# A change to a kernel

A Trainium2 kernel in raw Bass. Each change is traced through the code before it is run; then its result is given, and at the end why.

## The inputs

From the reference program:

~~~python
D_MODEL = 1024
BATCH = 1
SEQ = 256
DEPTH = 1
N_HEADS = 8
HEAD_DIM = D_MODEL // (2 * N_HEADS)
V_DIM = 2 * HEAD_DIM
ATT_QK_WIDTH = N_HEADS * 2 * HEAD_DIM
ATT_V_WIDTH = N_HEADS * V_DIM
ROPE_DIM = HEAD_DIM // 4
ROPE_THETA = 500000.0
Q_BLOCK = 128
POOL_WINDOWS = (2, 4, 8, 16)
N_POOL_GROUPS = 4
POOL_GROUP_IN = 128
POOL_WIDTH = N_POOL_GROUPS * POOL_GROUP_IN
POOL_GROUP_OUT = D_MODEL // N_POOL_GROUPS
N_BRANCHES = 2
D_FF = 4 * D_MODEL
IN_WIDTH = 2 * ATT_QK_WIDTH + ATT_V_WIDTH + POOL_WIDTH + N_BRANCHES * D_MODEL
RMS_EPS = 1e-6
MEM_LEN = 256
HEAD_DIM_2 = 64
NSA_HEADS = D_MODEL // 128
NSA_KV_HEADS = NSA_HEADS // 4
NSA_GROUP = NSA_HEADS // NSA_KV_HEADS
NSA_WIDTH = NSA_HEADS * HEAD_DIM_2
NSA_KV_WIDTH = NSA_KV_HEADS * HEAD_DIM_2
CMP_BLOCK = 32
CMP_STRIDE = 16
CMP_HIDDEN = 2 * HEAD_DIM_2
SLC_BLOCK = 64
N_SELECT = 8
WINDOW = 256
NSA_QBLOCK = SLC_BLOCK
GLA_HEADS = 4
GLA_DK = 64
GLA_DV = 128
GLA_KEY_WIDTH = GLA_HEADS * GLA_DK
GLA_GATE_RANK = 16
def setup_inputs(seed=0):
    out = dict(first_inputs(seed))
    for name, value in second_inputs(seed + 1).items():
        if name != "x":
            out[name + "_2"] = value
    return out
def setup_inputs(seed=0):
    import zlib
    import numpy as np
    out = dict(_drawn_inputs(seed))
    spreads = {}
    factors = {'lam_k1': 3.466,
     'lam_q2': 3.657,
     'subln_g': 5.096,
     'norm_mlp_g': 2.691,
     'ln_mix_g_2': 3.661,
     'nsa_gate_b_2': 5.892,
     'cmp_pos_k_2': 8.0,
     'gla_b_alpha_2': 3.26,
     'gla_norm_g_2': 8.0,
     'ln_x_g_2': 8.0,
     'ln_mem_g_2': 8.0,
     'ln_ffn_g_2': 13.692,
     'conv_b_2': 18.196,
     'ln_final_g_2': 7.948,
     'cmp_pos_v_2': 3.666}
    for name, (base, spread) in spreads.items():
        noise = np.random.default_rng([zlib.crc32(name.encode()), seed]).standard_normal(out[name].shape)
        drawn = base * np.exp(spread * noise) if base else spread * noise
        out[name] = __import__('jax').numpy.asarray(drawn.astype(out[name].dtype))
    for name, factor in factors.items():
        out[name] = (out[name] * factor).astype(out[name].dtype)
    return out
~~~

## The kernel

This version passes the check below. Parts that the changes do not touch are left out, as marked.

~~~python
import math
from contextlib import ExitStack
import numpy as np
import concourse.bass as bass
from concourse import mybir
F32 = mybir.dt.float32
I32 = mybir.dt.int32
ALU = mybir.AluOpType
ACT = mybir.ActivationFunctionType
AX = mybir.AxisListType.X
EPS = 1e-6
F32R = mybir.dt.float32r
NLOW = 4
NHIGH = 4
UNIT = 2048
ROPE_THETA = 500000.0
TWO_PI = 2.0 * math.pi
C1 = 6.28125
C2 = float(np.float32(np.round((TWO_PI - C1) * 2 ** 21) / 2 ** 21))
C3 = float(np.float32(TWO_PI - C1 - C2))
# ... lines 21 to 28 stand in the diff
_at = 0
for _name, _width in (("ident", 128), ("cm", 256), ("dist", 384), ("cdist", 30), ("cmask", 30), ("up", 128),
                      ("un", 128), ("reset", 256), ("freq", 8)):
    CONST[_name] = (_at, _width)
    _at += _width
NCONST = _at
NPOOL = 1536
def shape_constants():
    c = np.zeros((128, NCONST + NPOOL), np.float32)
# ... lines 38 to 55 left out
    put("reset", np.broadcast_to((np.arange(256) % 64 != 0), (128, 256)))
    put("freq", np.broadcast_to(np.float32(ROPE_THETA) ** (-np.arange(0, 16, 2, dtype=np.float32) / 16), (128, 8)))
    pool = np.zeros((128, 4, 3, 128), np.float64)
    for g, w in enumerate((2, 4, 8, 16)):
        for n, (so, to) in enumerate(((0, 0), (0, 128), (128, 128))):
# ... lines 61 to 64 left out
class Tok:
    def __init__(self, eng=None, sem=None, val=None):
        self.eng, self.sem, self.val, self.sig = eng, sem, val, False
class Prog:
    def __init__(self, nc, ctx):
# ... lines 70 to 72 left out
        self.sem = {e: ctx.enter_context(nc.semaphore("s_" + e)) for e in self.q}
# ... lines 74 to 78 left out
    def dma(self, eng, fns, after, sem):
        for fn in fns:
            self.dmas[sem] = self.dmas.get(sem, 0) + 16
            self.q[eng].append((fn, tuple(after), None, sem))
        return Tok(sem=sem, val=self.dmas[sem])
    def emit(self):
        for q in self.q.values():
            for _, after, _, _ in q:
                for t in after:
                    if t.sem is None:
# ... lines 89 to 96 left out
        def run(name):
            def body(eng):
                seen = {}
                for fn, after, t, dsem in self.q[name]:
                    need = {}
                    for a in after:
                        s = a.sem if a.sem is not None else self.sem[a.eng]
# ... lines 104 to 113 left out
                    elif t.sig:
                        ins.then_inc(self.sem[name], 1)
# ... lines 116 to 124 left out
        self.free = []
# ... lines 126 to 144 left out
    def take(self):
        b = self.b[self.n % len(self.b)]
        self.n += 1
        return b
def two_blocks(nc, A, out):
    ctx = ExitStack()
    with ctx:
        P = Prog(nc, ctx)
        def sb(name, *shape, dt=F32):
            return ctx.enter_context(nc.sbuf_tensor(name, list(shape), dt))
        def sem(name):
            return ctx.enter_context(nc.semaphore(name))
        def mm(o, l, r, start, stop, after=()):
            return P.put("pe", lambda: nc.tensor.matmul(o, l, r, start=start, stop=stop,
                                                        skip_group_check=True), after)
        def tr(o, i, after=()):
            n = i.shape[0]
            return P.put("pe", lambda: nc.tensor.transpose(o, i, ident[0:n, 0:n]), after)
        def act(o, i, f, after=(), bias=0.0, scale=1.0, acc=None):
# ... lines 164 to 166 left out
        def tt(o, a, b, op, after=()):
            return P.put("dve", lambda: nc.vector.tensor_tensor(o, a, b, op), after)
        def gtt(o, a, b, op, after=()):
# ... lines 170 to 174 left out
        def stt(o, a, s, b, op0, op1, after=()):
            return P.put("dve", lambda: nc.vector.scalar_tensor_tensor(o, a, s, b, op0, op1), after)
        def cp(o, a, after=()):
            return P.put("dve", lambda: nc.vector.tensor_copy(o, a), after)
        def acp(o, a, after=()):
            return act(o, a, ACT.Copy, after)
        def rmax(o, a, after=()):
            return P.put("dve", lambda: nc.vector.reduce_max(o, a, AX), after)
        def rsum(o, a, after=()):
            return P.put("dve", lambda: nc.vector.reduce_sum(o, a, AX), after)
        def recip(o, a, after=()):
            return P.put("dve", lambda: nc.vector.reciprocal(o, a), after)
        def load(eng, name, *pairs, after=()):
            e = {"sp": nc.sync, "act": nc.scalar, "pool": nc.gpsimd}[eng]
            return P.dma(eng, [(lambda d=d, s=s: e.dma_start(d, s)) for d, s in pairs], after, sem("l_" + name))
# ... lines 190 to 198 left out
        X = sb("X", 128, 2, 1024)
# ... lines 200 to 202 left out
        HT = Split(HTh[:], HTl[:], HTf[:])
# ... lines 204 to 206 left out
        psc = grow
        subg = sb("subg", 128, 128)
        glag = sb("glag", 128, 128)
        gateb = sb("gateb", 128, 24)
        lamv = sb("lamv", 128, 4, 64)
        wpool = sb("wpool", 128, 4, 256)
        walp = sb("walp", 16, 256)
        w2 = sb("w2", 128, 3, 64)
        VR = sb("VR", 128, 2, 128)
        VC = sb("VC", 128, 2, 88)
        posi = sb("posi", 128, 2, dt=I32)
# ... lines 218 to 238 left out
        PS = ctx.enter_context(nc.psum_tensor("PS", [128, 8, 512], F32))
        big = Banks([PS[:, i, :] for i in range(4)])
        scb = Banks([])
        scb.half = [Bank(PS[:, 4, :]), Bank(PS[:, 5, :])]
        scb.b = [Pair(scb.half, PS[:, 4:6, :])]
        tpb = Banks([PS[:, 6, :]])
        ob = Banks([PS[:, 7, :]])
        small = Banks([])
        small.b = [tpb.b[0], ob.b[0]]
        plan = []
        def v3(ap, K, n):
            return ap[:, 0:K * n].rearrange("p (k n) -> p k n", k=K)
        def block_of(w, k0, K, c0, n):
            return w[128 * k0:128 * (k0 + K), c0:c0 + n].rearrange("(k p) n -> p k n", p=128)
        def planned(key, w, k0, K, c0, n):
            plan.append((key, K, n, [(lambda a: v3(a, K, n), block_of(w, k0, K, c0, n))]))
        def plan_wide(key, w, c0, n=1024):
            for c in range(c0, c0 + n, 512):
                for k0 in range(0, w.shape[0] // 128, 4):
                    planned(key, w, k0, 4, c, 512)
        def plan_tall(key, w, c0, n):
            for c in range(c0, c0 + n, 256):
                planned(key, w, 0, 8, c, 256)
        def plan_rows(key, w):
            for k0 in range(0, w.shape[0] // 128, 2):
                planned(key, w, k0, 2, 0, 1024)
        w1, w2_ = A["w_in"][0], A["w_in_2"][0]
# ... lines 266 to 271 left out
        plan_wide("out", A["w_out"][0], 0)
        plan_tall("up", A["w_up"][0], 0, 4096)
        plan_rows("down", A["w_down"][0])
        plan_tall("kx", A["w_xkv_2"][0], 0, 512)
        plan_wide("vx", A["w_xkv_2"][0], 512, 512)
# ... lines 277 to 284 left out
        plan.append(("small", 8, 40, [(lambda a: v3(a, 8, 40)[:, :, 0:24], block_of(w2_, 0, 8, 1280, 24)),
                                      (lambda a: v3(a, 8, 40)[:, :, 24:40], block_of(w2_, 0, 8, 2840, 16))]))
        planned("w1k", A["cmp_w1_k_2"][0], 0, 16, 0, 128)
        planned("qkb", w2_, 0, 8, 1304, 256)
        planned("w1v", A["cmp_w1_v_2"][0], 0, 16, 0, 128)
        planned("qkb", w2_, 0, 8, 1560, 256)
        plan_wide("vb", w2_, 1816, 512)
        plan_wide("rb", w2_, 2328, 512)
        plan_tall("merge", w2_, 2856, 2048)
        for c in range(0, 1024, 512):
            planned("bn", A["w_branch_nsa_2"][0], 0, 4, c, 512)
            planned("bg", A["w_branch_gla_2"][0], 0, 4, c, 512)
        plan_wide("out2", A["w_out_2"][0], 0)
        plan_tall("xq", A["w_xq_2"][0], 0, 512)
        plan_wide("xo", A["w_xo_2"][0], 0)
        for j in range(11):
            planned("up2", A["w_up_2"][0], 0, 8, 256 * j, 256)
            planned("up2", A["w_up_2"][0], 0, 8, 2816 + 256 * j, 256)
        plan_rows("down2", A["w_down_2"][0])
        low_sem = [sem(f"low_s{i}") for i in range(NLOW)]
        loaded, ready, done = [], [], []
        state = {"ev": 0}
        def load_unit():
            m = len(loaded)
            key, K, n, pieces = plan[m]
            slot = low[m % NLOW][0]
            free = [done[m - NLOW]] if m >= NLOW else []
            loaded.append(P.dma("sp", [(lambda d=f(slot[:]), src=src: nc.sync.dma_start(d, src))
                                       for f, src in pieces], free, low_sem[m % NLOW]))
        def split_unit():
            m = len(ready)
            key, K, n, _ = plan[m]
            f, r = low[m % NLOW]
            h = high[m % NHIGH]
            free = [done[m - NHIGH]] if m >= NHIGH else []
# ... lines 320 to 326 stand in the diff
            m = len(done)
            while len(loaded) < min(len(plan), m + NLOW):
                load_unit()
            while upto is not None and len(ready) < min(len(plan), upto, m + NHIGH):
                split_unit()
        def take(key, skip=0):
            m = len(done) + skip
            assert plan[m][0] == key, (plan[m][0], key)
            while len(loaded) < min(len(plan), len(done) + NLOW):
                load_unit()
            while len(ready) < min(len(plan), m + 3, len(done) + NHIGH):
                split_unit()
            K, n = plan[m][1:3]
            return Split(v3(high[m % NHIGH][:], K, n), v3(low[m % NLOW][1][:], K, n),
                         v3(low[m % NLOW][0][:], K, n)), ready[m]
        def mm3(o, l, r, first, last, after=()):
            mm(o, l.hi, r.hi, first, False, after)
            mm(o, l.hi, r.lo, False, False)
            return mm(o, l.lo, r.hi, False, last)
        def split_psum(dst, src, after, free=()):
# ... lines 347 to 351 left out
        def evac(o, a, after, scale=None):
            state["ev"] ^= 1
            return acp(o, a, after) if state["ev"] else cp(o, a, after)
        def dep(after, k, i):
            return after(k, i) if callable(after) else after
        def wide(key, hT, after, fin, K=8, pool=None):
            bs = [(pool or big).take() for _ in range(2)]
            for k0 in range(0, K, 4):
                w, t = take(key)
                for i in range(2):
                    for k in range(4):
                        m = mm3(bs[i].ap, hT[:, k0 + k, i * 128:i * 128 + 128], w[:, k, :], k0 + k == 0,
                                k0 + k == K - 1, [*t, *dep(after, k0 + k, i), *(bs[i].free if k0 == 0 else [])])
                    if i == 1:
                        done.append(m)
                    if k0 == K - 4:
                        fin(i, bs[i], m)
                    yield
        def run_all(g):
            for _ in g:
                pass
        def turned(w, c, t, hT, o, b, K, after, n=256, width=128):
            for k in range(K):
                m = mm3(o, w[:, k, c:c + width], hT[:, k, 0:n], k == 0, k == K - 1,
                        [*t, *dep(after, k, None), *b.free])
            return m
        def tall(key, hT, after, fin, K=8, pool=None, nb=2):
            w, t = take(key)
            for m0 in range(0, nb, 2):
                b = (pool or big).take()
                for h in range(2):
                    m = turned(w, 128 * (m0 + h), t, hT, b.ap[:, 256 * h:256 * h + 256], b, K, after)
                    if h == 0:
                        yield
                if m0 + 2 >= nb:
                    done.append(m)
                fin(b, b.ap.rearrange("p (a n) -> p a n", a=2), m, m0)
                yield
        xd = A["x"][0].rearrange("(i p) d -> p i d", p=128)
        t_x0 = load("sp", "x0", (X[:, 0, :], xd[:, 0, :]))
        o_id = CONST["ident"][0]
        t_cst0 = load("act", "id", (cst[:, o_id:o_id + 128], A["shape_constants"][:, o_id:o_id + 128]))
        t_g0 = load("act", "g0", (VR[0:8, 0, :], A["norm_attn_g"][0].rearrange("(k p) -> k p", p=128)))
        t_x1_ = load("sp", "x1", (X[:, 1, :], xd[:, 1, :]))
        t_xi = [t_x0, t_x1_]
        load_unit()
        load_unit()
# ... lines 399 to 425 stand in the diff
        m1 = tr(b.ap[:, 0:8], VR[0:8, 0, :], [t_cst0, t_g0])
        t_vc0 = cp(VC[:, 0, 0:8], b.ap[:, 0:8], [m1])
        b.free = [t_vc0]
        def columns_of_rows():
            b = qbanks.take()
            tr(b.ap[:, 0:88], VR[0:88, 0, :], [t_vr, *b.free])
            m2 = tr(b.ap[:, 128:210], VR[0:82, 1, :])
            cp(VC[:, 0, 8:88], b.ap[:, 8:88], [m2])
            e = cp(VC[:, 1, 0:82], b.ap[:, 128:210])
            b.free = [e]
            return e
        G_ATT, G_MLP, G_MIX, G_X, G_MEM, G_FFN = (VC[:, 0, 8 * j:8 * j + 8] for j in range(6))
# ... lines 438 to 440 left out
        def rms_rows(x, i, xn, after, s0, junk=None, after2=()):
            a = act(xn if junk is None else junk, x, ACT.Square, [*after, *after2], acc=st[:, s0:s0 + 1])
            d = ts(st[:, s0 + 1:s0 + 2], st[:, s0:s0 + 1], 1.0 / 1024, EPS, ALU.mult, ALU.add, [a])
# ... lines 444 to 446 left out
        def turn(src, dst, n, i, gain, after, free, pool=None):
            out_t = []
            pool = pool or big
            for k0 in range(0, n, 4):
                b = pool.take()
                kk = min(4, n - k0)
                for k in range(kk):
                    m = tr(b.ap[:, 128 * k:128 * k + 128], src(k0 + k), [*after, *b.free, t_cst0] if k == 0 else [])
                v = b.ap[:, 0:128 * kk].rearrange("p (k n) -> p k n", k=kk)
                o = dst[:, k0:k0 + kk, i * 128:i * 128 + 128]
                if gain is not None:
                    e = tt(o.f, v, gain[:, k0:k0 + kk].unsqueeze(2).broadcast_to([128, kk, 128]), ALU.mult,
# ... lines 459 to 469 left out
        def norm_steps(x, halves, gain, dst, deps, free=(), nfree=()):
            P.put("act", lambda: nc.scalar.activation(eps[:, 1:2], eps[:, 0:1], ACT.Sqrt), [t_eps])
            for i in range(2):
# ... lines 473 to 476 left out
                d = ts(st[:, s0 + 2:s0 + 3], st[:, s0:s0 + 1], st[:, s0 + 1:s0 + 2], 1024.0 * EPS, ALU.add, ALU.add,
# ... lines 478 to 482 left out
                for k0 in (0, 4):
                    e = turn(lambda k: XN[:, i, 128 * (k + k0):128 * (k + k0) + 128], dst[:, k0:k0 + 4, :], 4, i,
                             gain[:, k0:k0 + 4], [d], free)
                    for k in range(k0, k0 + 4):
                        deps[i, k] = e
                    yield
        def norm_turn(x, halves, gain, dst, fill=None, ratio=1.0, **kw):
            deps = {}
            steps = norm_steps(x, halves, gain, dst, deps, **kw)
            weave(steps, fill if fill is not None else iter(()), ratio)
            return lambda k, i: deps[i, k] if i is not None else deps[0, k] + deps[1, k]
        def filler_part(g, n):
            for _ in range(n):
                next(g)
                yield
        def chain(*gens):
            for g in gens:
                yield from g
        def weave(main, fill, ratio, until=None):
            acc = 0.0
            for _ in main:
                if until is not None and until():
                    break
                acc += ratio
                while acc >= 1.0:
                    acc -= 1.0
                    next(fill, None)
            for _ in fill:
                pass
        Q = ar(0, 2, 1024)
        Kn = ar(2048, 2, 1024)
        QT = ar(4096, 8, 256)
        KT = ar(6144, 8, 256)
        V = ar(8192, 2, 1024)
        UP = ar(10240, 2, 512)
        DT = ar(11264, 4, 256)
# ... lines 519 to 531 stand in the diff
            t1, t2 = v[:, :, 0:8], v[:, :, 8:16]
            s = cs[:, i, 0, :].unsqueeze(1).broadcast_to([128, 16, 8])
            c = cs[:, i, 1, :].unsqueeze(1).broadcast_to([128, 16, 8])
            a = tt(rt[:, 0, 0], t1, s, ALU.mult, [*after, t_cs])
            b = tt(rt[:, 0, 1], t2, s, ALU.mult)
            c1 = tt(t1, t1, c, ALU.mult, [b])
            c2 = tt(t2, t2, c, ALU.mult)
            e1 = tt(t1, t1, rt[:, 0, 1], ALU.subtract, [c2])
            return [e1, tt(t2, t2, rt[:, 0, 0], ALU.add)]
        def project(key, dst, after, cc=0, K=8):
# ... lines 542 to 546 left out
            run_all(wide(key, HT, after, fin))
            return res
        def project_steps(key, dst, after, out_, n):
            for j in range(n):
# ... lines 551 to 555 left out
                yield from wide(key, HT, after, fin)
                out_.append(res)
        def rope_steps(buf, e, dst, out_):
            for i in range(2):
                r = rope(buf, i, [e[0][i], e[1][i]])
                yield
                out_.append(turn(lambda k: buf[:, i, 128 * k:128 * k + 128], dst, 8, i, None, r, [], pool=qbanks))
# ... lines 563 to 566 left out
        run_all(project_steps("q", Q, t_h, e_q, 2))
        t_vc = columns_of_rows()
        vc_ready.append(t_vc)
        d = cp(st[:, 8:10], posi[:], [t_pos, t_cst])
# ... lines 571 to 576 left out
        for j, sh in enumerate((0.0, 0.25)):
            a = ts(k[:, :, 8 * j:8 * j + 8], u[:, :, 8 * j:8 * j + 8], 1.0 / TWO_PI, sh, ALU.mult, ALU.add, after=[d])
        a = ts(k, k, MAGIC, -MAGIC, ALU.add, ALU.add, after=[a])
        a = stt(r, k, -C1, u, ALU.mult, ALU.add, after=[a])
        a = stt(r, k, -C2, r, ALU.mult, ALU.add, after=[a])
        d = stt(r, k, -C3, r, ALU.mult, ALU.add, after=[a])
        for j, add in enumerate((0.0, math.pi / 2)):
            a = ts(r[:, :, 8 * j:8 * j + 8], r[:, :, 8 * j:8 * j + 8], add, math.pi, ALU.add, ALU.min, after=[d])
# ... lines 585 to 588 left out
        d = tt(junk[:, 0, :], lamv[:, 0, :], lamv[:, 1, :], ALU.mult, [t_lam])
        d2 = tt(junk[:, 1, :], lamv[:, 2, :], lamv[:, 3, :], ALU.mult)
        d = rsum(lm[:, 0:2], junk[:, 0:2, :], [d2])
        a = act(lm[:, 2:4], lm[:, 0:2], ACT.Exp, [d])
        t_nlam = stt(lm[:, 4:5], lm[:, 3:4], -(0.8 - 0.6 * math.exp(0.0)), lm[:, 2:3], ALU.add, ALU.subtract, [a])
        nlam = lm[:, 4:5]
        weave(rope_steps(Q, e_q, QT, t_qT), project_steps("k", Kn, t_h, e_k, 2), 2.0)
        weave(rope_steps(Kn, e_k, KT, t_kT), project_steps("v", V, t_h, e_v, 2), 2.0)
# ... lines 597 to 608 left out
        wt_free = [[], []]
        e_a = {}
        def attn1(n):
# ... lines 612 to 615 left out
            S = wk(1024 * par, 4, 256)[:, :, 0:kend]
# ... lines 617 to 625 left out
            d = tt(S, sv, cm[:, 256 - kend:256].unsqueeze(1).broadcast_to([128, 4, kend]), ALU.add,
# ... lines 627 to 629 left out
            a = softmax_pairs(S, 4, 0.125, [d], o)
# ... lines 631 to 634 left out
            for hh in range(2):
                d1 = ts(S[:, hh, :], S[:, hh, :], r[:, hh:hh + 1], None, ALU.mult, after=[d])
            for hh in range(2):
                d = stt(S[:, hh, :], S[:, 2 + hh, :], r[:, 2 + hh:3 + hh], S[:, hh, :], ALU.mult, ALU.add,
# ... lines 639 to 641 left out
            for hh in range(2):
                for kt in range(nk):
                    j = hh * nk + kt
                    m = tr(b.ap[:, 128 * j:128 * j + 128], S[:, hh, 128 * kt:128 * kt + 128],
                           [d, *b.free] if j == 0 else [])
            wT = wk(2048 + 512 * par, 512)
            e = acp(wT[:, 0:256 * nk], b.ap[:, 0:256 * nk], [m, *wt_free[par]])
# ... lines 649 to 659 left out
            wt_free[par] = [m]
# ... lines 661 to 668 left out
        def staggered(make, count, hook=None):
            live = {}
            for n in range(count + 2):
                if n < count:
                    live[n] = make(n)
                    next(live[n], None)
                    yield
                if n - 1 in live:
                    next(live[n - 1], None)
# ... lines 678 to 684 left out
                if n - 1 in live:
                    next(live[n - 1], None)
# ... lines 687 to 691 left out
        def gates1():
            def fin(j):
                def f(i, b, m):
# ... lines 695 to 697 left out
                    d = ts(g, g, 0.5, 0.5, ALU.mult, ALU.add, after=[e])
# ... lines 699 to 702 left out
                    e_g[i, j] = gtt(gv, gv, subg[:].unsqueeze(1).broadcast_to([128, 4, 128]), ALU.mult, [d, t_bc])
                return f
            for j in (2, 3, 0, 1):
                yield from wide("gate", HT, t_h, fin(j), pool=gate_banks)
        def pool_out():
            for g2 in range(2):
                for i in range(2):
                    b = rest_banks.take()
                    for gg in range(2):
                        g = 2 * g2 + gg
                        m = mm(b.ap[:, 256 * gg:256 * gg + 256], DT[:, g, i * 128:i * 128 + 128], wpool[:, g, :],
                               True, True, [*e_d, *b.free, t_ws])
                    o = MG[:, i, 512 * g2:512 * g2 + 512]
                    e = tt(o, b.ap, psc[:, 512 * g2:512 * g2 + 512], ALU.mult, [m, t_bc, *t_kT[0], *t_kT[1]])
                    b.free = [e]
                    e_p2[i, g2] = gtt(o, o, GT[:, i, 1024 + 512 * g2:1536 + 512 * g2], ALU.mult,
                                      [e, e_g[i, 2 + g2]])
# ... lines 720 to 722 left out
        gate_banks.b, rest_banks.b = big.b[0:2], big.b[2:4]
        t_pm = load("pool", "pm", (AR[:, 2048:2048 + NPOOL], A["shape_constants"][:, NCONST:NCONST + NPOOL]),
                    after=[*t_kT[0], *t_kT[1]])
        e_d = []
        def pool_branch():
# ... lines 728 to 733 left out
            yield from wide("pool", HT, t_h, fin, pool=gate_banks)
# ... lines 735 to 744 left out
        e_m = {}
        t_mT = {}
        MT = ars(4096, 6144, 8, 256)
        def merge_rows(i):
            s8 = st[:, 64 + 16 * i:80 + 16 * i]
            P.put("act", lambda: nc.scalar.activation(eps[:, 1:2], eps[:, 0:1], ACT.Sqrt), [t_eps])
            d = ts(s8[:, 0:8], s8[:, 0:8], 1.0 / 128, EPS, ALU.mult, ALU.add, after=e_a[i])
# ... lines 752 to 755 left out
            for g2 in range(2):
                for h in range(4 * g2, 4 * g2 + 4):
                    hd = slice(128 * h, 128 * h + 128)
                    d = stt(AN[:, i, hd], AN[:, i, hd], s8[:, h:h + 1], GT[:, i, hd], ALU.mult, ALU.mult,
                            [a, e_g[i, g2]])
                hd = slice(512 * g2, 512 * g2 + 512)
                e_m[i, g2] = tt(MG[:, i, hd], MG[:, i, hd], AN[:, i, hd], ALU.add, [d, e_p2[i, g2]])
                yield
        def merge_turn(i):
            for g2 in range(2):
                e = turn(lambda k: MG[:, i, 128 * k + 512 * g2:128 * k + 512 * g2 + 128], MT[:, 4 * g2:4 * g2 + 4, :],
                         4, i, None, [e_m[i, g2]], wt_free[0] + wt_free[1])
                for k in range(4):
# ... lines 769 to 775 stand in the diff
            next(fill)
        weave(staggered(attn1, 8, hook1), fill, ATTN_RATIO)
        m1 = merge_rows(1)
        next(m1)
        run_all(merge_turn(0))
# ... lines 781 to 803 stand in the diff
        def raw_steps(x_e, gain, deps, nfree):
            for i in range(2):
                for j in range(2):
                    while (i, j) not in x_e:
                        yield
                    yield
                    e = turn(lambda k: X[:, i, 512 * j + 128 * k:512 * j + 128 * k + 128],
                             HT[:, 4 * j:4 * j + 4, :], 4, i, gain[:, 4 * j:4 * j + 4], [x_e[i, j]], [])
                    for k in range(4 * j, 4 * j + 4):
                        deps[i, k] = e
                    a = squares(i, j, [x_e[i, j], *nfree], 4 * i)
                s0 = 4 * i
                d = ts(st[:, s0 + 2:s0 + 3], st[:, s0:s0 + 1], st[:, s0 + 1:s0 + 2], 1024.0 * EPS, ALU.add, ALU.add,
                       [a])
                d = ts(st[:, s0 + 2:s0 + 3], st[:, s0 + 2:s0 + 3], 1.0 / 1024, None, ALU.mult, after=[d])
                deps["inv", i] = recip(st[:, 112 + i:113 + i], st[:, s0 + 2:s0 + 3], [d])
        def deps_of(deps):
            return lambda k, i: deps[i, k] if i is not None else deps[0, k] + deps[1, k]
        t_grow = load("pool", "grow", (grow[:], A["final_norm_g"].rearrange("(a n) -> a n", a=1)
# ... lines 823 to 829 stand in the diff
        ZT = ars(0, 8192, 32, 256)
        z_t = []
        def z_fin(j):
            def f(b, bv, m, m0):
                o = ZT[:, 2 * j:2 * j + 2, :]
                a = act(o.f, bv, ACT.Relu, [m, *all_mT, *t_x1])
                b.free = [a]
                z_t.append(split_f(o, [tt(o.f, o.f, o.f, ALU.mult, [a])]))
            return f
        for j in range(16):
            run_all(tall("up", HT, t_h2, z_fin(j)))
        def residual_rows(key, hT, ntile, z_of, out_, scale=None):
            bs = {(i, j): big.take() for i in range(2) for j in range(2)}
            def part(i, k0, w, t):
                for j in range(2):
                    b = bs[i, j]
                    for k in range(2):
                        kk = k0 + k
                        m = mm3(b.ap, hT[:, kk, i * 128:i * 128 + 128], w[:, k, 512 * j:512 * j + 512],
                                kk == 0, kk == ntile - 1, [*t, *z_of(kk), *(b.free if kk == 0 else [])])
                    b.last = m
                return m
            for k0 in range(0, ntile - 8, 2):
                w, t = take(key)
                part(0, k0, w, t)
                done.append(part(1, k0, w, t))
                yield
            us = [take(key, a) for a in range(4)]
            last = len(done) + 4
            for i in range(2):
                for q, (w, t) in enumerate(us):
                    m = part(i, ntile - 8 + 2 * q, w, t)
                    if i == 1:
                        done.append(m)
                    if q == 3:
                        for j in range(2):
                            b = bs[i, j]
                            xo = X[:, i, 512 * j:512 * j + 512]
                            if scale is None:
                                e = tt(xo, b.ap, xo, ALU.add, [b.last])
                            else:
                                c, e = scale[i]
                                e = stt(xo, b.ap, c, xo, ALU.mult, ALU.add, [b.last, e])
                            out_[i, j] = e
                            b.free = [e]
                    if i == 1:
                        ahead(last + TILE_AHEAD)
# ... lines 877 to 879 left out
        t_mem = load("pool", "mem", (MEM, A["mem_2"][0].rearrange("(i p) d -> p i d", p=128)), after=all_mT)
        t_mt = []
        def memory_turn():
            for i in range(2):
                d = rms_rows(MEM[:, i, :], i, MEM[:, i, :], [t_mem], 8 + 4 * i, junk=XN[:, i, :], after2=[n1["inv", 0], n1["inv", 1]])
                yield
                for k0 in (0, 4):
                    t_mt.extend(turn(lambda k: MEM[:, i, 128 * (k + k0):128 * (k + k0) + 128], MEMT[:, k0:k0 + 4, :],
                                     4, i, G_MEM[:, k0:k0 + 4], [d], all_m, pool=small))
                    yield
        x2_e = {}
        main = residual_rows("down", ZT, 32, lambda kk: [z_t[kk // 2]], x2_e,
                             scale=[(st[:, 112 + i:113 + i], n1["inv", i]) for i in range(2)])
        weave(main, memory_turn(), 0.5, until=lambda: (0, 1) in x2_e)
        def row_rms(i, after):
# ... lines 895 to 897 left out
            d = ts(st[:, s0 + 2:s0 + 3], st[:, s0:s0 + 1], st[:, s0 + 1:s0 + 2], 1024.0 * EPS, ALU.add, ALU.add, [a])
            d = recip(st[:, s0 + 2:s0 + 3], st[:, s0 + 2:s0 + 3], [d])
            return act(st[:, s0 + 3:s0 + 4], st[:, s0 + 2:s0 + 3], ACT.Sqrt, [d], scale=1024.0)
        def scaled_turn(i, a, gain, deps):
            d = ts(XN[:, i, :], X[:, i, :], st[:, 4 * i + 3:4 * i + 4], None, ALU.mult, after=[a])
            for k0 in (0, 4):
                e = turn(lambda k: XN[:, i, 128 * (k + k0):128 * (k + k0) + 128], HT[:, k0:k0 + 4, :], 4, i,
                         gain[:, k0:k0 + 4], [d], [], pool=small)
                for k in range(k0, k0 + 4):
# ... lines 907 to 909 left out
        def two_norms(i):
            P.put("act", lambda: nc.scalar.activation(eps[:, 1:2], eps[:, 0:1], ACT.Sqrt), [t_eps])
            a = row_rms(i, [[x2_e[i, j], *t_mt] for j in range(2)])
            yield
            for j in range(2):
                h = slice(512 * j, 512 * j + 512)
                xf_e[i, j] = stt(X[:, i, h], X[:, i, h], st[:, 4 * i + 3:4 * i + 4], grow[:, h], ALU.mult, ALU.mult,
# ... lines 917 to 941 left out
        def memory_steps():
# ... lines 943 to 952 left out
            for j in range(2):
                yield from tall("kx", MEMT, [*t_mt, *x2_e.values()], kx_fin(j), pool=xbanks)
# ... lines 955 to 964 left out
        t_h = deps_of(n2)
# ... lines 966 to 1024 left out
        b.free = [e]
# ... lines 1026 to 1032 left out
        b.free = [d]
# ... lines 1034 to 1039 left out
        b.free = [e_al]
# ... lines 1041 to 1047 left out
        def compress():
            for c in range(2):
                w, t = take(("w1k", "w1v")[c])
                b = gbanks.take()
                for j in range(16):
                    m = mm3(b.ap[0:30, 0:128], Z2[c][:, j, :], w[:, j, :], j == 0, j == 15,
                            [*t, t_z2[c], *b.free] if j == 0 else [])
                done.append(m)
                yield
                xn, y_ = HG[0:30, c, :], HY[0:30, c, :]
                e = cp(xn, b.ap[0:30, 0:128], [m, *t_x2])
                b.free = [e]
                d = tt(y_, xn, xn, ALU.mult, [e])
                d = ts(y_, y_, 0.044715, 1.0, ALU.mult, ALU.add, after=[d])
                d = tt(y_, y_, xn, ALU.mult, [d])
                a = act(y_, y_, ACT.Tanh, [d], scale=math.sqrt(2.0 / math.pi))
                d = ts(y_, y_, 0.5, 0.5, ALU.mult, ALU.add, after=[a])
                t_g = tt(xn, xn, y_, ALU.mult, [d])
                yield
                x_ = HC[:, c, :]
                b = small.take()
                m = tr(b.ap[:, 0:30], xn, [t_g, *b.free])
                t_g = cp(x_, b.ap[:, 0:30], [m])
                b.free = [t_g]
                yield
                b = gbanks.take()
                if c == 0:
                    m = mm(b.ap[:, 0:30], w2[:, 0:2, :].rearrange("p a d -> p (a d)"), x_, True, True,
                           [t_g, t_ws, *b.free])
                    e = cp(KC[0:64, 0, :], b.ap[0:64, 0:15], [m])
                    e = cp(KC[64:128, 0, :], b.ap[64:128, 15:30])
                else:
                    for h in range(2):
                        m = mm(b.ap[0:15, 64 * h:64 * h + 64], x_[:, 15 * h:15 * h + 15], w2[:, 2, :], True, True,
                               [t_g, t_ws, *b.free])
                    e = cp(VC2[0:15], b.ap[0:15, 0:128].rearrange("p (h d) -> p h d", h=2), [m])
                b.free = [e]
                t_c.append(e)
                yield
        e_qk = []
        def qk_fin(j):
            def f(b, bv, m, m0):
                e = evac((QB, KB)[j], bv, [m, *t_z])
                b.free = [e]
                e_qk.append(e)
            return f
        gbanks, mbanks = Banks([]), Banks([])
        gbanks.b, mbanks.b = big.b[0:2], big.b[2:4]
        e_og = []
        def gla():
            reset = const("reset")
            b = gbanks.take()
            for c in range(2):
                m = mm(b.ap[:, 256 * c:256 * c + 256], walp[:, 128 * c:128 * c + 128], AL[0:16, :], True, True,
                       [e_al, t_ws, *b.free])
            for c in range(2):
                d = ts(EB[:, c, :], b.ap[:, 256 * c:256 * c + 256], BA[:, c:c + 1], None, ALU.add, after=[m, t_vc, *t_z])
# ... lines 1105 to 1111 left out
            for c in range(2):
                d = P.put("dve", lambda c=c: nc.vector.tensor_tensor_scan(EB[:, c, :], reset, EN[:, c, :], 0.0,
                                                                           ALU.mult, ALU.add), [d])
            ev = EB[:].rearrange("p c (n t) -> p (c n) t", t=64)
            lv = EL[:].rearrange("p c (n t) -> p (c n) t", t=64)
            d = tt(lv, ev[:, :, 63:64].broadcast_to([128, 8, 64]), ev, ALU.subtract, [d])
# ... lines 1118 to 1137 left out
            for n in range(3):
# ... lines 1139 to 1143 left out
                for c in range(2):
                    for h in range(2):
# ... lines 1146 to 1150 left out
                        else:
                            d = stt(o, views[n][rr, c, :], EB[rr, c, 64 * n + 63:64 * n + 64], inc, ALU.mult,
                                    ALU.add, [m, d_s[n], *t_z])
# ... lines 1154 to 1158 left out
            for i in range(2):
# ... lines 1160 to 1166 left out
                for p in range(2):
                    d = tt(at[:, 2 * p:2 * p + 2, :], bb[p].ap[:, 0:256].rearrange("p (h n) -> p h n", h=2),
                           up.unsqueeze(1).broadcast_to([128, 2, 128]), ALU.min, [m])
                    bb[p].free = [d]
                d = tt(at, at, un.unsqueeze(1).broadcast_to([128, 4, 128]), ALU.max, [d])
                yield
                bb = (gbanks.take(), gbanks.take())
                for p in range(2):
# ... lines 1175 to 1179 left out
                    for half in range(2):
                        n = 2 * i + half
                        if n == 0:
                            continue
                        for q in range(2):
                            m = mm(bb[p].ap[64 * half:64 * half + 64, 128 * q:128 * q + 128],
# ... lines 1186 to 1197 left out
                d = ts(s4[:, 0:4], s4[:, 0:4], 1.0 / 128, EPS, ALU.mult, ALU.add, after=[d])
# ... lines 1199 to 1202 left out
                d = tt(og, og, s4[:, 0:4].unsqueeze(2).broadcast_to([128, 4, 128]), ALU.mult, [a])
                d = tt(og, og, glag[:].unsqueeze(1).broadcast_to([128, 4, 128]), ALU.mult, [d, t_bc])
                sf = sq.rearrange("p h d -> p (h d)")
                d1 = ts(sf, sf, 0.5, 0.5, ALU.mult, ALU.add, after=[a2])
                d1 = tt(rv, rv, sf, ALU.mult, [d1])
                d = tt(OG[:, i, :], OG[:, i, :], rv, ALU.mult, [d1, d])
                e_ao.append(d)
                yield
            for i in range(2):
                e_og.extend(turn(lambda k: OG[:, i, 128 * k:128 * k + 128], OGT, 4, i, None, [e_ao[i]], e_ao, pool=gbanks))
                yield
        e_ao = []
# ... lines 1215 to 1222 stand in the diff
                b.free = [e]
                res.append(e)
            yield from wide(key, HT, t_h, fin, pool=mbanks)
        e_mg = []
        def merges():
            def fin(j):
                def f(b, bv, m, m0):
                    o = MRG[:, 2 * j:2 * j + 2, :]
                    e = sig_part(o, bv, [m, t_memdone, *t_c])
                    b.free = [e]
                    e_mg.append(ts(o, o, 0.5, 0.5, ALU.mult, ALU.add, after=[e]))
                return f
            for j in range(8):
                yield from tall("merge", HT, t_h, fin(j), pool=mbanks)
# ... lines 1237 to 1241 left out
        wt_free = [[t_memdone], [t_memdone]]
        def nsa(n):
# ... lines 1244 to 1247 left out
            S = wk(1024 * par, 4, 256)
# ... lines 1249 to 1262 left out
            for v in range(2):
                slope = 2.0 ** -(4 * v + g + 1)
                dc = stt(pc[:, v, :], cdist[:, i, :], -slope, b2[v].ap[:, 0:15], ALU.mult,
                         ALU.add, [m2, *wk_free[par]])
                b2[v].free = [dc]
            for v in range(2):
                slope = 2.0 ** -(4 * v + g + 1)
                d = stt(S[:, 2 * v:2 * v + 2, 0:kend], dd.unsqueeze(1).broadcast_to([128, 2, kend]), -slope,
                        bv[:, v, :, 0:kend], ALU.mult, ALU.add, [m, *wk_free[par]])
            b.free = [d]
            o = 32 + 12 * par
            Sv = S[:, :, 0:kend]
# ... lines 1275 to 1295 left out
            for v in range(2):
                b = (tpb, ob)[v].take()
                for br in range(2):
                    for kt in range(nk):
                        j = br * nk + kt
                        m = tr(b.ap[:, 128 * j:128 * j + 128], S[:, 2 * v + br, 128 * kt:128 * kt + 128],
                               [d, *b.free] if j == 0 else [])
                wT = wk(2048 + 512 * v, 512)
                e = acp(wT[:, 0:256 * nk], b.ap[:, 0:256 * nk], [m, *wt_free[v]])
# ... lines 1305 to 1310 left out
            e = acp(cT[0:15], b.ap[0:15, 0:256].rearrange("p (v n) -> p v n", v=2), [m, *wt_free[0], *wt_free[1]])
# ... lines 1312 to 1314 left out
            for v in range(2):
# ... lines 1316 to 1328 left out
                wt_free[v] = [m]
# ... lines 1330 to 1334 left out
        def alternate(a, b, na, nb):
            while True:
                alive = False
                for gen, k in ((a, na), (b, nb)):
                    for _ in range(k):
                        try:
                            next(gen)
# ... lines 1342 to 1355 left out
        for half in range(2):
# ... lines 1357 to 1374 left out
        t_x3, t_h = list(x3_e.values()), deps_of(n3)
# ... lines 1376 to 1390 left out
        def xattn(h):
            par = h % 2
            S = wk(512 * par, 2, 256)
# ... lines 1394 to 1451 left out
        weave(residual_tiles("xo", OX, lambda k, i: [e_ox[k]], 4, x4_e), ffn_norm(), 1.0)
        t_h = deps_of(n4)
# ... lines 1454 to 1460 left out
        def ffn_tail():
            par, o, Y, bg, a = tails.pop(0)
# ... lines 1463 to 1466 left out
        for j in range(11):
            bu, bg = fbanks.take(), fbanks.take()
# ... lines 1469 to 1475 left out
            Y = wk(1024 * par + 512, 2, 256)
# ... lines 1477 to 1499 left out
        s_out = sem("s_out")
# ... lines 1501 to 1543 left out
~~~

## The check

Each version is built for the chip and then run in the instruction-level simulator with its race detector on. The run must end, and the outputs must be finite and agree with the reference within bounds. A version can fail by a data race, a semaphore race, a deadlock, NaN or inf, wrong values, a read of memory that it has not written, or a refusal by the build. The simulator fills memory that was never written with NaN and refuses most reads of bytes that still belong to an earlier tile. The race detector takes semaphore waits and drains, with what follows from them, as order. Queue order serves between TensorE's matmuls and transposes, except in the row-tile case below; on another engine it does not order a compute instruction's write after an earlier compute instruction's read, whatever the distance. It also counts as data races, when nothing orders them, two engines on one PSUM bank and 32-partition quadrant, reads included; two matmuls from different row tiles of one tiling mode into one bank and quadrant; and two Pool instructions in which different Q7 cores both read or both write the same 16 partitions, the cores being counted from each operand's start partition. A wait on an engine's compute instruction covers its earlier compute instructions. Most reads of SBUF or PSUM bytes last written under another tensor's name are refused, padding included.

## Change 1, to the kernel above

~~~diff
--- before.py
+++ after.py
@@ -21,8 +21,12 @@
 MAGIC = 12582912.0
 FAR = 1e34
 NSA_RATIO = 1.4
+FIRST = "---S-S-"
+OUT_RATIO = 1.5
+HOOK_AT = 5
+POOL_FIRST = (1,)
 TILE_AHEAD = 2
-POOL_SPLITS = ()
+POOL_SPLITS = ("vb", "rb", "merge", "qkb", "bn", "bg", "v", "pool")
 TWO_NORMS = "M0MM0M1M0M10MM1MM1MM"
 ATTN_RATIO = 1.0
 CONST = {}
@@ -320,7 +324,7 @@
             half = K * n // 2
             for o in (0, half):
                 a = acp(h[:, o:o + half], f[:, o:o + half], [loaded[m], *free])
-                d = (gtt if key in POOL_SPLITS else tt)(r[:, o:o + half], f[:, o:o + half], h[:, o:o + half],
+                d = (gtt if key in POOL_SPLITS or m in POOL_FIRST else tt)(r[:, o:o + half], f[:, o:o + half], h[:, o:o + half],
                                                         ALU.subtract, [a])
             ready.append([d])
         def ahead(upto=None):
@@ -399,27 +403,6 @@
         assert o_id == 0
         t_cst = load("sp", "cst", (cst[:, 128:NCONST], A["shape_constants"][:, 128:NCONST]))
         ahead()
-        def rows(v, k):
-            return v.rearrange("(k p) -> k p", p=128)
-        vr0 = [("norm_mlp_g", 8, 8), ("ln_mix_g_2", 16, 8), ("ln_x_g_2", 24, 8),
-               ("ln_mem_g_2", 32, 8), ("ln_ffn_g_2", 40, 8), ("conv_b_2", 48, 22), ("gla_b_alpha_2", 70, 2)]
-        pairs = [(VR[o:o + n, 0, :], rows(A[nm][0], n)) for nm, o, n in vr0]
-        pairs.append((VR[72:88, 0, :], A["cmp_pos_k_2"][0].rearrange("(j e) d -> j (e d)", e=2)))
-        for tap in range(3):
-            pairs.append((VR[22 * tap:22 * tap + 22, 1, :], rows(A["conv_w_2"][0, tap], 22)))
-        pairs.append((VR[66:82, 1, :], A["cmp_pos_v_2"][0].rearrange("(j e) d -> j (e d)", e=2)))
-        t_vr = load("pool", "vr", *pairs)
-        t_pos = P.dma("pool", [lambda: nc.gpsimd.dma_start(posi[:], A["positions"][0].rearrange("(i p) -> p i", p=128), allow_slow_non_contiguous=True)], [], sem("l_pos"))
-        t_lam = load("pool", "lam", *[(lamv[:, j, :], A[nm][0:1].broadcast_to([128, 64]))
-                                     for j, nm in enumerate(("lam_q1", "lam_k1", "lam_q2", "lam_k2"))])
-        t_bc = load("pool", "bc", (subg[:], A["subln_g"][0:1].broadcast_to([128, 128])),
-                    (glag[:], A["gla_norm_g_2"][0:1].broadcast_to([128, 128])),
-                    (gateb[:], A["nsa_gate_b_2"][0:1].broadcast_to([128, 24])),
-                    (psc[:], A["pool_scale"][0:1].broadcast_to([128, 1024])))
-        t_ws = load("pool", "ws", (wpool[:], A["w_pool"][0].rearrange("g c d -> c g d")),
-                    (walp[:], A["gla_w_alpha2_2"][0]),
-                    (w2[:, 0, :], A["cmp_w2_k_2"][0]), (w2[:, 1, :], A["cmp_w2_k_2"][0]),
-                    (w2[:, 2, :], A["cmp_w2_v_2"][0]))
         vc_ready = []
         t_eps = P.put("dve", lambda: nc.vector.memset(eps[:, 0:1], 1.0), ())
         b = tpb.take()
@@ -519,13 +502,33 @@
         GT = ar(12288, 2, 2048)
         cs = ar(16384, 2, 4, 8)
         rt = ar(16448, 2, 2, 16, 8)
+        def rows(v, k):
+            return v.rearrange("(k p) -> k p", p=128)
+        vr0 = [("norm_mlp_g", 8, 8), ("ln_mix_g_2", 16, 8), ("ln_x_g_2", 24, 8),
+               ("ln_mem_g_2", 32, 8), ("ln_ffn_g_2", 40, 8), ("conv_b_2", 48, 22), ("gla_b_alpha_2", 70, 2)]
+        pairs = [(VR[o:o + n, 0, :], rows(A[nm][0], n)) for nm, o, n in vr0]
+        pairs.append((VR[72:88, 0, :], A["cmp_pos_k_2"][0].rearrange("(j e) d -> j (e d)", e=2)))
+        for tap in range(3):
+            pairs.append((VR[22 * tap:22 * tap + 22, 1, :], rows(A["conv_w_2"][0, tap], 22)))
+        pairs.append((VR[66:82, 1, :], A["cmp_pos_v_2"][0].rearrange("(j e) d -> j (e d)", e=2)))
+        t_vr = load("pool", "vr", *pairs)
+        t_pos = P.dma("pool", [lambda: nc.gpsimd.dma_start(posi[:], A["positions"][0].rearrange("(i p) -> p i", p=128), allow_slow_non_contiguous=True)], [], sem("l_pos"))
+        t_lam = load("pool", "lam", *[(lamv[:, j, :], A[nm][0:1].broadcast_to([128, 64]))
+                                     for j, nm in enumerate(("lam_q1", "lam_k1", "lam_q2", "lam_k2"))])
+        t_bc = load("pool", "bc", (subg[:], A["subln_g"][0:1].broadcast_to([128, 128])),
+                    (glag[:], A["gla_norm_g_2"][0:1].broadcast_to([128, 128])),
+                    (gateb[:], A["nsa_gate_b_2"][0:1].broadcast_to([128, 24])),
+                    (psc[:], A["pool_scale"][0:1].broadcast_to([128, 1024])))
+        t_ws = load("pool", "ws", (wpool[:], A["w_pool"][0].rearrange("g c d -> c g d")),
+                    (walp[:], A["gla_w_alpha2_2"][0]),
+                    (w2[:, 0, :], A["cmp_w2_k_2"][0]), (w2[:, 1, :], A["cmp_w2_k_2"][0]),
+                    (w2[:, 2, :], A["cmp_w2_v_2"][0]))
         def first_split():
-            ahead(1)
-            yield
-            yield
-            yield
-            ahead(2)
-            yield
+            for c in FIRST:
+                if c == "S":
+                    ahead(len(ready) + 1)
+                else:
+                    yield
         t_h = norm_turn(X, [([t], [t]) for t in t_xi], G_ATT, HT, fill=first_split())
         def rope(buf, i, after):
             v = buf[:, i, :].rearrange("p (m d) -> p m d", d=64)
@@ -769,7 +772,7 @@
                     t_mT[4 * g2 + k, i] = e
                 yield
         def hook1(n):
-            if n == 5:
+            if n == HOOK_AT:
                 yield from merge_rows(0)
         fill = chain(pool_branch(), gates1(), pool_out())
         for _ in range(2):
@@ -781,23 +784,24 @@
         def residual_tiles(key, hT, after, K, out_):
             us = [take(key, a) for a in range(K // 2)]
             last = len(done) + len(us)
-            for i in range(2):
-                for j in range(2):
-                    b = big.take()
-                    for k0 in range(0, K, 4):
-                        w, t = us[(j * K + k0) // 4]
-                        for k in range(4):
-                            m = mm3(b.ap, hT[:, k0 + k, i * 128:i * 128 + 128], w[:, k, :], k0 + k == 0,
-                                    k0 + k == K - 1, [*t, *dep(after, k0 + k, i), *(b.free if k0 == 0 else [])])
-                        if i == 1:
-                            done.append(m)
-                        if k0 == K - 4:
-                            xo = X[:, i, 512 * j:512 * j + 512]
-                            out_[i, j] = e = tt(xo, b.ap, xo, ALU.add, [m])
-                            b.free = [e]
-                        if i == 1:
-                            ahead(last + TILE_AHEAD)
-                        yield
+            bs = {(i, j): big.take() for i in range(2) for j in range(2)}
+            steps = [(0, j, k0) for k0 in range(0, K, 4) for j in range(2)]
+            steps += [(1, j, k0) for j in range(2) for k0 in range(0, K, 4)]
+            for i, j, k0 in steps:
+                b = bs[i, j]
+                w, t = us[(j * K + k0) // 4]
+                for k in range(4):
+                    m = mm3(b.ap, hT[:, k0 + k, i * 128:i * 128 + 128], w[:, k, :], k0 + k == 0,
+                            k0 + k == K - 1, [*t, *dep(after, k0 + k, i), *(b.free if k0 == 0 else [])])
+                if i == 1:
+                    done.append(m)
+                if k0 == K - 4:
+                    xo = X[:, i, 512 * j:512 * j + 512]
+                    out_[i, j] = e = tt(xo, b.ap, xo, ALU.add, [m])
+                    b.free = [e]
+                if i == 1:
+                    ahead(last + TILE_AHEAD)
+                yield
         def squares(i, j, after, s0):
             return act(XN[:, i, 512 * j:512 * j + 512], X[:, i, 512 * j:512 * j + 512], ACT.Square, after,
                        acc=st[:, s0 + j:s0 + j + 1])
@@ -823,7 +827,7 @@
                                       .broadcast_to([128, 1024])), after=[e_p2[i, j] for i in range(2) for j in range(2)])
         x1_e, n1 = {}, {}
         weave(residual_tiles("out", MT, lambda k, i: t_mT[k, i], 8, x1_e),
-              chain(m1, merge_turn(1), raw_steps(x1_e, G_MLP, n1, [])), 1.0)
+              chain(m1, merge_turn(1), raw_steps(x1_e, G_MLP, n1, [])), OUT_RATIO)
         t_x1, t_h2 = list(x1_e.values()), deps_of(n1)
         all_m = list(e_m.values())
         all_mT = [t for v in t_mT.values() for t in v]
@@ -1215,8 +1219,15 @@
         MRGtmp = [XN[:, 1, 512 * i:512 * i + 512].rearrange("p (h d) -> p h d", h=4) for i in range(2)]
         e_vb, e_rb = [], []
         lin = gla()
+        comp = compress()
+        next(comp)
+        ahead(len(done) + 2)
         next(lin)
-        weave(compress(), chain(*[tall("qkb", HT, t_h, qk_fin(j), pool=mbanks) for j in range(2)]), 0.5)
+        qk = chain(*[tall("qkb", HT, t_h, qk_fin(j), pool=mbanks) for j in range(2)])
+        for c in "cqccqccqccq":
+            next(comp if c == "c" else qk, None)
+        run_all(comp)
+        run_all(qk)
         def rows_to(key, dst, res):
             def fin(i, b, m):
                 e = evac(dst[:, i, 0:512], b.ap, [m])
~~~

### Trace

1. The diff in order.
   - Constants: `FIRST`, `OUT_RATIO = 1.5`, `HOOK_AT = 5` and `POOL_FIRST = (1,)` are new. `POOL_SPLITS` gains eight keys.
   - `split_unit`: the subtraction that writes the `low[..][1]` slots goes to Pool for those keys and for unit 1.
   - The Pool-queue loads (`t_vr`, `t_pos`, `t_lam`, `t_bc`, `t_ws`) are issued after the arena views are made.
   - `first_split` is driven by a string.
   - `hook1` uses `HOOK_AT`, whose value is the old 5.
   - `residual_tiles` takes four `big` banks (PSUM banks 0 to 3) at the start and interleaves its tiles.
   - The weave around "out" runs at 1.5 instead of 1.0.
   - `compress`, `gla` and `qkb` are interleaved by hand, using `gbanks` (banks 0, 1) and `mbanks` (banks 2, 3).

2. Pool splits: is the residue write ordered after the old readers of `r`? The Pool instruction waits only for `a`. That `a = acp(h..., [loaded[m], *free])` waits for `done[m - NHIGH]`, the last matmul of the unit four back. `NLOW` and `NHIGH` are both 4, so the `r` slot belongs to that same unit. The chain matmul, ScalarE, Pool is complete.
   `ready` holds only the second half's token, but a wait on an engine's compute instruction covers its earlier compute instructions. The halves touch the same partitions on the same cores, and all operands are SBUF, which GpSimd may use. The DMA that refills `f` waits for `done`, whose matmuls waited for `ready`. This place closes.

3. Moved loads: does anything read those bytes or names earlier? The transpose between the two places reads `VR[0:8, 0, :]`, written by `t_g0`; in `VR[:, 0, :]` `t_vr` starts at row 8, and its other pieces go to `VR[:, 1, :]`. `columns_of_rows` reads `t_vr` only when called, after the q projection. `lamv`, `posi` and `subg` are used later in the printed lines. Could Pool deadlock behind a split? Every wait takes a token created earlier in the emission, so the emission order itself satisfies all waits.

4. `first_split`: "---S-S-" gives three yields, `ahead(1)`, a yield, `ahead(2)`, a yield. `ahead` loads up to four units before splitting, so `loaded[0]` and `loaded[1]` exist. Unit 1 goes to Pool. Nothing is lost, since `weave` drains the fill.

5. `residual_tiles` for "out", K = 8. Let `big.n` be n0 on entry. The dict order gives bs[0,0] = slot n0, bs[0,1] = n0+1, bs[1,0] = n0+2, bs[1,1] = n0+3, all mod 4: the whole pool. The steps are (0,0,0), (0,1,0), (0,0,4), (0,1,4), (1,0,0), (1,0,4), (1,1,0), (1,1,4). A tile on i = 0 is therefore open across another tile's step.

6. Who else takes from `big` meanwhile? The fill is `chain(m1, merge_turn(1), raw_steps(...))`. Both `merge_turn` and `raw_steps` call `turn` with no `pool`, and `turn` says `pool = pool or big`. `take` is `self.b[self.n % len(self.b)]`, with no look at whether the bank is open. The first fill transpose therefore takes slot n0+4, which is the bank of bs[0,0]. Does timing keep it away from an open tile?

7. Fill calls at ratio 1.5: one after step 1, two after step 2, one after step 3, two after step 4, one after step 5. `next(m1)` has already run `merge_rows(1)` to its first yield. Lines 752 to 755 are left out and may hold h yields. `merge_turn(1)` then runs its first half at call h+2 and its second at call h+3.
   h can be bounded from the passing code. At ratio 1.0 the old step 6 read `t_mT[k, 1]` for k = 4 to 7 after five calls, and a missing key would have stopped the build. So h+3 is at most 5 and h is 0, 1 or 2.

8. h = 0 or 1: the first half of `merge_turn(1)` runs at call 2 or 3, both right after step 2. At that point bs[0,0] has only k0 = 0 accumulated. The transposes fill `b.ap[:, 128 * k:...]` for k = 0 to 3, all 512 columns of the bank. They wait for `[*after, *b.free, t_cst0]`, and `b.free` is the token from before step 1, because `residual_tiles` renews it only at `b.free = [e]` in its last k0. An evacuation `e` by another engine then reads the bank.
   Step 3 is (0,0,4): its matmuls write that bank and wait for `*t` and `dep(after, k0 + k, i)`, which is `t_mT[4..7, 0]` from `merge_turn(0)`. `(b.free if k0 == 0 else [])` gives nothing. No wait on the new evacuation exists, so a TensorE write and that read on one bank and quadrant are unordered. The Trainium skill's PSUM page calls this pairing a collision that the hardware does not arbitrate.

9. h = 2: `merge_turn(1)` runs at calls 4 and 5, after (0,0) and (0,1) have closed; their `b.free = [e]` orders that. `raw_steps` begins at call 6, finds (0,0) and yields. Call 7 follows step 5, (1,0,0), which opened bs[1,0]. Its `turn` takes slot n0+6, exactly bs[1,0], with a stale `b.free`. Step 6, (1,0,4), then writes that bank, waiting for `t_mT[4..7, 1]` and the weights, not for the evacuation that follows those transposes. The same race appears on another tile.

10. The values suffer too: the transposes replace the partial sum, and the later matmuls with `start` False cannot restore it. The old code took one bank per tile, so rotation kept the fill off the open one. `residual_rows` also holds four banks, but its printed fill `memory_turn` uses `pool=small`; that protection is absent here.

11. Interleaved compress: does the plan order hold? `next(comp)` finishes w1k. In "cqccqccqccq", each `qkb` unit takes two q's and each half of `compress` four yields, so `done` grows w1k, qkb, w1v, qkb, as planned, and the `take` assertions hold. `next(comp)` leaves its `gbanks` bank with a stale `free` until resumed; `gla` takes the other bank first, and whether it takes a second before its first yield lies in left-out lines. No finding there.

12. Weighing: the shared `big` rotation around "out" puts a transpose and its evacuation into an open accumulation bank for every possible h, with no wait between the evacuation and the next matmul. This is structural and comes early in the run. The build has no printed reason to refuse it. The forecast is a data race on a PSUM bank, with wrong values as its companion, met later at the comparison.

Verdict before the run: it fails with a data race (chance of passing: 5 in 100).

### Result

The version failed with a data race.

~~~text
PsumBankConflict: PSUM bank conflict (core 0): Activation READ(PS) and the earlier PE WRITE(PS) both use PSUM bank 2, partitions 0-31, and nothing orders them: the earlier instruction is PE instruction #727 and engine Activation is only synchronized with PE instructions through #715.
Prior Instruction I-852 :  PE Matmult out=[dt.float32@PS_set+1024:[[4096, 128], [1, 512]]] in=[dt.float32r@high3_set+1536:[[2048, 128], [1, 512]], dt.float32r@AR_r_54_set+7936:[[18432, 128], [1, 128]]] start_tensor_calc=False stop_tensor_calc=True tile_size=(128, 128) tile_position=(0, 0)  update:S[s_pe]++1
Current Instruction I-5699 : ACT Activation wait:S[s_pe]>=82 out=[dt.float32r@AR_r_54_set+4224:[[18432, 128], [256, 4], [1, 128]]] in=[dt.float32@PS_set+1024:[[4096, 128], [1, 512]], 0, 1, 0] func=ActivationFunctionType.Copy  update:S[s_act]++1
~~~

## Trying a fix

Step 8 found it: PE #715 ends `merge_turn(1)`'s transposes in bank 2, #727 is the twelfth matmul of step (0,0,4), and the unordered reader is the `MT` evacuation. Both `turn` calls in the fill need banks outside `big`; `small`, as in `memory_turn`, supplies them.

~~~diff
--- before.py
+++ after.py
@@ -768,5 +768,5 @@
             for g2 in range(2):
                 e = turn(lambda k: MG[:, i, 128 * k + 512 * g2:128 * k + 512 * g2 + 128], MT[:, 4 * g2:4 * g2 + 4, :],
-                         4, i, None, [e_m[i, g2]], wt_free[0] + wt_free[1])
+                         4, i, None, [e_m[i, g2]], wt_free[0] + wt_free[1], pool=small)
                 for k in range(4):
                     t_mT[4 * g2 + k, i] = e
@@ -813,5 +813,5 @@
                     yield
                     e = turn(lambda k: X[:, i, 512 * j + 128 * k:512 * j + 128 * k + 128],
-                             HT[:, 4 * j:4 * j + 4, :], 4, i, gain[:, 4 * j:4 * j + 4], [x_e[i, j]], [])
+                             HT[:, 4 * j:4 * j + 4, :], 4, i, gain[:, 4 * j:4 * j + 4], [x_e[i, j]], [], pool=small)
                     for k in range(4 * j, 4 * j + 4):
                         deps[i, k] = e
~~~

The fill around "out" now transposes in banks 6 and 7, so the four open tiles keep banks 0 to 3. `small` shares its bank objects with `tpb` and `ob`, so `free` likely carries attention's last reads. Remaining risks are left-out fills around later `residual_tiles` calls, which likely use `scaled_turn` and thus `small`, and the open `gbanks` bank of `compress` beside `next(lin)`. A pass is likelier than not. Chance of passing: 77 in 100.

The patched version passed the check.

The run confirms that the patch cures the fault in the check, with every edit of the change kept; the patched version was not run on a chip. Neither hunk was tested alone, and the try's claim that both `turn` calls need banks outside `big` was too strong. By the printed lines, with the first hunk alone the four `turn` calls of `raw_steps` would take slots n0+4 to n0+7, the banks of tiles (0,0), (0,1), (1,0) and (1,1) in that order. Each call comes after its tile has entered `x_e` and its `b.free` has been renewed. The fill's transposes, `merge_turn(0)`'s too, now rotate over two banks instead of four. What `small` carries from attention rested on left-out lines. `turn` still falls back to `big`, a trap for any other fill around `residual_tiles`.

## Why change 1 failed

The rule: an accumulation group that fills its bank, as each tile here does, owns it until its last matmul and evacuation, and `take` does not know that. `b.free` describes only closed uses. Before the change a tile spanned two steps with at most one fill `take` between them, too few to rotate back to its bank.

A run on a chip would go wrong too (not run): the transposes overwrite a partial sum whatever the timing. If the two accesses also meet in time, the PSUM page says that an error is raised and that a colliding read mostly returns wrong data.

The trace in hindsight. The forecast was right, and steps 5 to 8 decided it. The left-out lines 752 to 755 kept h open in the trace. The message narrows it: with h = 0 both halves of `merge_turn(1)` would precede step (0,0,4), putting four more transposes between the evacuated ones and its twelve matmuls. The distance of twelve therefore points to h = 1, and the case of step 9 did not arise. Step 10's overwritten sums have the same cause, and the patched version removes it. Steps 2, 3, 4 and 11 found nothing, and the patched version passes with those edits kept.

To carry over. When a change makes a generator hold several PSUM banks of a rotating pool across its yields, check which pool every generator woven with it takes from, since a rotation that ignores open accumulation groups can hand out a held bank.
